# Opening of the first layer rebuilt: hand-ordered prologue for modulation, first h blocks and pair-0 projections, with new PSUM shares and later gate and V projections

A Trainium2 kernel in Tile, reviewed for correctness before it was run.

## The reference

~~~python
import math
import jax, jax.numpy as jnp
from jax import lax
import numpy as np
D_MODEL = 1024
BATCH = 1
SEQ = 1024
DEPTH = 2
CHUNK = 64
Q_BLOCK = 128
N_MIXERS = 2
N_A_LAYERS = (DEPTH + 1) // 2
N_B_LAYERS = DEPTH // 2
FOX_HEADS = 16
FOX_HEAD_DIM = D_MODEL // FOX_HEADS
GLA_HEADS = 4
GLA_DK = D_MODEL // 2
GLA_DV = D_MODEL
GLA_HK = GLA_DK // GLA_HEADS
GLA_HV = GLA_DV // GLA_HEADS
GLA_RANK = 16
GLA_TAU = 16.0
FFN_HIDDEN = int(math.ceil(8 * D_MODEL / 3 / 256) * 256)
N_MOD = 6
EPS = 1e-6
kernel_name = "fox_gla_adaln_hybrid_trunk"
def rms_norm(x, g):
    xf = x.astype(jnp.float32)
    y = xf * lax.rsqrt(jnp.mean(xf * xf, axis=-1, keepdims=True) + EPS)
    return (y * g.astype(jnp.float32)).astype(x.dtype)
def modulate(h, shift, scale):
    return h * (1.0 + scale[:, None, :]) + shift[:, None, :]
def forgetting_attention(h, w_in, b_f, w_out):
    B, S, _ = h.shape
    proj = h @ w_in
    q, k, v, f_logit = jnp.split(proj, [D_MODEL, 2 * D_MODEL, 3 * D_MODEL], axis=-1)
    q = q.reshape(B, S, FOX_HEADS, FOX_HEAD_DIM)
    k = k.reshape(B, S, FOX_HEADS, FOX_HEAD_DIM)
    v = v.reshape(B, S, FOX_HEADS, FOX_HEAD_DIM)
    log_f = jax.nn.log_sigmoid(f_logit.astype(jnp.float32) + b_f.astype(jnp.float32))
    cum = jnp.cumsum(log_f, axis=1).transpose(0, 2, 1)
    scale = FOX_HEAD_DIM ** -0.5
    outs = []
    for blk in range(S // Q_BLOCK):
        qs, qe = blk * Q_BLOCK, (blk + 1) * Q_BLOCK
        logits = jnp.einsum('bqhd,bkhd->bhqk', q[:, qs:qe], k[:, :qe]).astype(jnp.float32) * scale
        logits = logits + cum[:, :, qs:qe, None] - cum[:, :, None, :qe]
        mask = (qs + jnp.arange(Q_BLOCK))[:, None] >= jnp.arange(qe)[None, :]
        logits = jnp.where(mask[None, None], logits, -jnp.inf)
        p = jax.nn.softmax(logits, axis=-1).astype(v.dtype)
        outs.append(jnp.einsum('bhqk,bkhd->bqhd', p, v[:, :qe]))
    o = jnp.concatenate(outs, axis=1).reshape(B, S, D_MODEL)
    return o @ w_out
def gated_linear_attention(h, w_in, w_a2, b_a, g_o, w_out):
    B, S, _ = h.shape
    N = S // CHUNK
    proj = h @ w_in
    q, k, v, r, a_lr = jnp.split(
        proj, [GLA_DK, 2 * GLA_DK, 2 * GLA_DK + GLA_DV, 2 * GLA_DK + 2 * GLA_DV], axis=-1)
    log_alpha = jax.nn.log_sigmoid((a_lr @ w_a2 + b_a).astype(jnp.float32)) / GLA_TAU
    q = (q.astype(jnp.float32) * GLA_HK ** -0.5).reshape(B, N, CHUNK, GLA_HEADS, GLA_HK)
    k = k.astype(jnp.float32).reshape(B, N, CHUNK, GLA_HEADS, GLA_HK)
    v = v.astype(jnp.float32).reshape(B, N, CHUNK, GLA_HEADS, GLA_HV)
    b = jnp.cumsum(log_alpha.reshape(B, N, CHUNK, GLA_HEADS, GLA_HK), axis=2)
    b_last = b[:, :, -1]
    q_in = q * jnp.exp(b)
    k_in = k * jnp.exp(-b)
    A = jnp.einsum('bnthk,bnshk->bnhts', q_in, k_in)
    tril = jnp.tril(jnp.ones((CHUNK, CHUNK), dtype=bool))
    A = jnp.where(tril, A, 0.0)
    o_intra = jnp.einsum('bnhts,bnshv->bnthv', A, v)
    k_dec = k * jnp.exp(b_last[:, :, None] - b)
    kv = jnp.einsum('bnshk,bnshv->bnhkv', k_dec, v)
    def step(state, xs):
        dec, kv_n = xs
        return dec[..., None] * state + kv_n, state
    state0 = jnp.zeros((B, GLA_HEADS, GLA_HK, GLA_HV), jnp.float32)
    _, s_prev = lax.scan(step, state0, (jnp.moveaxis(jnp.exp(b_last), 1, 0), jnp.moveaxis(kv, 1, 0)))
    o_inter = jnp.einsum('bnthk,nbhkv->bnthv', q_in, s_prev)
    o = (o_intra + o_inter).reshape(B, S, GLA_HEADS, GLA_HV)
    o = o * lax.rsqrt(jnp.mean(o * o, axis=-1, keepdims=True) + EPS)
    o = o.reshape(B, S, GLA_DV) * g_o.astype(jnp.float32)
    o = (o * jax.nn.silu(r.astype(jnp.float32))).astype(h.dtype)
    return o @ w_out
def swiglu(h, w_in, w_out):
    gate, up = jnp.split(h @ w_in, 2, axis=-1)
    return (jax.nn.silu(gate) * up) @ w_out
def setup_inputs(seed: int = 0) -> dict:
    key = jax.random.key(seed)
    ks = jax.random.split(key, 20)
    f32 = jnp.float32
    def nrm(k, shape, fan_in, mult=1.0):
        return jax.random.normal(k, shape, f32) * (mult * fan_in ** -0.5)
    D = D_MODEL
    fox_cols = 3 * D + FOX_HEADS
    gla_cols = 2 * GLA_DK + 2 * GLA_DV + GLA_RANK
    return {
        "x": jax.random.normal(ks[0], (BATCH, SEQ, D), f32),
        "c": jax.random.normal(ks[1], (BATCH, D), f32),
        "ada_w": nrm(ks[2], (DEPTH, D, N_MOD * D), D, 0.5),
        "ada_b": 0.01 * jax.random.normal(ks[3], (DEPTH, N_MOD * D), f32),
        "norm1_g": 1.0 + 0.02 * jax.random.normal(ks[4], (DEPTH, D), f32),
        "norm2_g": 1.0 + 0.02 * jax.random.normal(ks[5], (DEPTH, D), f32),
        "ffn_w_in": nrm(ks[6], (DEPTH, D, 2 * FFN_HIDDEN), D),
        "ffn_w_out": nrm(ks[7], (DEPTH, FFN_HIDDEN, D), FFN_HIDDEN),
        "fox_w_in": nrm(ks[8], (N_A_LAYERS, D, fox_cols), D),
        "fox_b_f": jax.random.uniform(ks[9], (N_A_LAYERS, FOX_HEADS), f32, 1.0, 4.0),
        "fox_w_out": nrm(ks[10], (N_A_LAYERS, D, D), D),
        "gla_w_in": nrm(ks[11], (N_B_LAYERS, D, gla_cols), D),
        "gla_w_a2": nrm(ks[12], (N_B_LAYERS, GLA_RANK, GLA_DK), GLA_RANK),
        "gla_b_a": 0.1 * jax.random.normal(ks[13], (N_B_LAYERS, GLA_DK), f32),
        "gla_g_o": 1.0 + 0.02 * jax.random.normal(ks[14], (N_B_LAYERS, GLA_DV), f32),
        "gla_w_out": nrm(ks[15], (N_B_LAYERS, GLA_DV, D), GLA_DV),
        "final_g": 1.0 + 0.02 * jax.random.normal(ks[16], (D,), f32),
    }
def reference(x, c, ada_w, ada_b, norm1_g, norm2_g, ffn_w_in, ffn_w_out,
              fox_w_in, fox_b_f, fox_w_out,
              gla_w_in, gla_w_a2, gla_b_a, gla_g_o, gla_w_out, final_g):
    c_act = jax.nn.silu(c)
    for i in range(DEPTH):
        mod = c_act @ ada_w[i] + ada_b[i]
        sh1, sc1, g1, sh2, sc2, g2 = jnp.split(mod, N_MOD, axis=-1)
        h = modulate(rms_norm(x, norm1_g[i]), sh1, sc1)
        j = i // N_MIXERS
        if i % N_MIXERS == 0:
            y = forgetting_attention(h, fox_w_in[j], fox_b_f[j], fox_w_out[j])
        else:
            y = gated_linear_attention(h, gla_w_in[j], gla_w_a2[j], gla_b_a[j], gla_g_o[j], gla_w_out[j])
        x = x + g1[:, None, :] * y
        h = modulate(rms_norm(x, norm2_g[i]), sh2, sc2)
        x = x + g2[:, None, :] * swiglu(h, ffn_w_in[i], ffn_w_out[i])
    return rms_norm(x, final_g)
_drawn_inputs = setup_inputs
def setup_inputs(seed=0):
    import zlib
    import numpy as np
    out = dict(_drawn_inputs(seed))
    spreads = {}
    factors = {'ada_b': 3.433,
     'norm1_g': 6.463,
     'norm2_g': 6.647,
     'gla_b_a': 5.56,
     'gla_g_o': 8.0,
     'final_g': 2.865}
    for name, (base, spread) in spreads.items():
        noise = np.random.default_rng([zlib.crc32(name.encode()), seed]).standard_normal(out[name].shape)
        drawn = base * np.exp(spread * noise) if base else spread * noise
        out[name] = __import__('jax').numpy.asarray(drawn.astype(out[name].dtype))
    for name, factor in factors.items():
        out[name] = (out[name] * factor).astype(out[name].dtype)
    return out
~~~

## The kernel before

This version passed the check below.

Parts that the change does not touch are left out, as marked.

~~~python
from collections import deque
from contextlib import ExitStack
import concourse.bass as bass
import concourse.tile as tile
from concourse import mybir
from concourse._compat import with_exitstack
from concourse.masks import make_identity
F32 = mybir.dt.float32
FR = mybir.dt.float32r
BF16 = mybir.dt.bfloat16
I32 = mybir.dt.int32
AF = mybir.ActivationFunctionType
ALU = mybir.AluOpType
P = 128
S = 1024
D = 1024
ND = D // P
HALF = 512
FH = 2816
NFH = FH // P
FOX_HEADS = 16
CH = 64
NB = S // (2 * CH)
EPS = 1e-6
NSLOT = 54
class Ring:
# ... lines 27 to 30 left out
    def __call__(self, shape, dtype, name):
# ... lines 32 to 34 left out
        return self.pool.tile(shape, dtype, tag=s, name=f"{name}_{s}_{self.n}")
# ... lines 36 to 39 left out
def trunk(ctx, tc, x, c, ada_w, ada_b, norm1_g, norm2_g, ffn_w_in, ffn_w_out,
# ... lines 41 to 44 left out
    cst = ctx.enter_context(tc.tile_pool(name="cst", bufs=1))
    sm = ctx.enter_context(tc.tile_pool(name="sm", bufs=2))
    big = ctx.enter_context(tc.tile_pool(name="big", bufs=1))
    psp = ctx.enter_context(tc.tile_pool(name="psp", bufs=1, space=bass.MemoryType.PSUM))
    names = [f"s{i}" for i in range(NSLOT)]
    H_SL, names = names[:16], names[16:]
    def ps_rings(*counts):
        r, i = [], 0
        for n in counts:
# ... lines 54 to 63 left out
    class Views:
        def __init__(self, slots, n, shape, nm, dtype=F32):
            self.v = []
            for s in slots:
                t = big.tile([P, n] + shape, dtype, tag=s, name=f"{nm}_{s}")
                self.v += [t[:, i] for i in range(n)]
            self.i = 0
        def __call__(self, *_):
            r = self.v[self.i % len(self.v)]
            self.i += 1
            return r
    def hsl(hf):
        if hf < 2:
            return slice(hf * HALF, (hf + 1) * HALF)
        return slice(hf * 256, (hf + 1) * 256)
    def width(hf):
        return HALF if hf < 2 else 256
    def psl(t, n=1):
        return slice(t * P, (t + n) * P)
    def run(g):
        for _ in g:
            pass
    ENG = {"P": mybir.EngineType.PE, "D": mybir.EngineType.DVE, "A": mybir.EngineType.Activation,
           "G": mybir.EngineType.Pool}
    def weave(a, ta, b, tb, lags=None):
# ... lines 89 to 92 left out
        while a_on or b_on:
# ... lines 94 to 101 left out
            else:
# ... lines 103 to 105 left out
                for e, h in hist.items():
                    if len(h) > lags[e] and h[-1 - lags[e]] is not None:
                        for i in bb[n:]:
                            if i.engine == ENG[e]:
                                tc.add_manual_dep(i, h[-1 - lags[e]].name, mybir.DependencyInfo(
                                    mybir.DependencyClass.NoSync, mybir.DependencyReason.DATA), reason="order")
    ident = cst.tile([P, P], F32, name="ident")
    make_identity(nc, ident)
    identb = cst.tile([P, P], BF16, name="identb")
    nc.vector.tensor_copy(identb, ident)
    ones = cst.tile([P, 1], F32, name="ones")
    nc.vector.memset(ones, 1.0)
    mhalf = cst.tile([P, 8], F32, name="mhalf")
    nc.vector.memset(mhalf, -0.5)
    maskb = cst.tile([P, P], BF16, name="maskb")
    tri = cst.tile([P, P], I32, name="tri")
# ... lines 122 to 142 left out
    def leave_ffn():
        if opr_:
            ws.q = deque(opr_["sg"] + list(opr_["r"].q))
            opr_.clear()
    def load_w(src, name, ws=ws):
        kk, m = src.shape[0] // P, src.shape[1]
        raw = wr([P, kk, m], F32, name)
# ... lines 150 to 158 left out
        for i in range(4):
            cs = slice(i * n // 4, (i + 1) * n // 4)
            (nc.gpsimd if i < 3 else nc.vector).tensor_sub(lo[:, cs], rw[:, cs], hi[:, cs].bitcast(F32))
        return w
    def load_w16(src, name, ws=ws):
        raw = wr([P, 8, 16], F32, name)
        nc.sync.dma_start(raw, src.rearrange("(k p) m -> p k m", p=P))
        w = ws([P, 8, P], FR, name)
        nc.gpsimd.memset(w.bitcast(F32), 0.0)
        split(w[:, :, 0:16], w[:, :, 32:48], raw)
        return w
    def sum16(out, t, ps):
        nc.scalar.copy(t, ps[32:48, :])
        nc.vector.tensor_add(out, ps[0:16, :], t)
    class Weights:
        def __init__(self, loads):
            self.loads = deque(loads)
            self.got = deque()
            self.depth = 3
        def next(self):
            while self.loads and len(self.got) < self.depth:
                f, *a = self.loads.popleft()
                self.got.append(f(*a))
            return self.got.popleft()
    def mm3(ps, ah, al, bh, bl, start, stop):
        nc.tensor.matmul(ps, ah, bh, start=start, stop=False)
        nc.tensor.matmul(ps, ah, bl, start=False, stop=False)
        nc.tensor.matmul(ps, al, bh, start=False, stop=stop)
    def proj(ps, w, hs, hf):
        cs = hsl(hf)
        for k in range(8):
            mm3(ps, w.hi[:, k, :], w.lo[:, k, :], hs[k].hi[:, cs], hs[k].lo[:, cs], k == 0, k == 7)
            yield 0.65
    def proj_tok(ps, w2, hs, t):
        ts_ = psl(t)
        for k in range(8):
            w = w2[k // 4]
            mm3(ps, hs[k].hi[:, ts_], hs[k].lo[:, ts_], w.hi[:, k % 4, :], w.lo[:, k % 4, :], k == 0, k == 7)
            yield 0.33
    acc_sl, s1_sl = names[9:10], names[10:11]
    fl = names[11:]
    acc_r = Ring(big, acc_sl)
    fr = deque(fl)
    take = lambda n: [fr.popleft() for _ in range(n)]
    xr = Ring(big, take(8))
    adr_sl = take(6)
    sqr = Ring(big, take(1))
    yv = Views(take(2), 2, [HALF], "y0")
    mrows = take(4)
    adr = Ring(big, adr_sl + mrows[1:] + acc_sl + s1_sl)
    mrows = Views(mrows[:1], 8, [P], "mrows").v
    wst = Ring(big, take(6))
    par, tp0, mp0 = ps_rings(5, 2, 1)
    xt = [xr([P, D], F32, f"xt{t}") for t in range(8)]
    def load_x(t):
        nc.sync.dma_start(xt[t], x[0, psl(t), :])
    adaw = ada_w.rearrange("l (k p) (j d m) -> l p k j d m", p=P, j=6, m=P)
    araw = {}
    def load_ada0(d):
        for kh in range(2):
            t = adr([P, 4, 2, P], F32, f"adas{d}{kh}")
            for j in range(2):
                nc.sync.dma_start(t[:, :, j, :], adaw[0, :, 4 * kh:4 * kh + 4, j, d, :])
            araw[(d, kh)] = t
    load_x(0)
    rows2 = mrows[1][0:32]
    nc.vector.memset(rows2, 0.0)
    nc.sync.dma_start(rows2[0:8, :], c.rearrange("o (j p) -> (o j) p", p=P))
    nc.sync.dma_start(rows2[8:16, :], gla_g_o.rearrange("o (j p) -> (o j) p", p=P))
    nc.sync.dma_start(rows2[16:20, :], gla_b_a.rearrange("o (j p) -> (o j) p", p=P))
    nc.sync.dma_start(rows2[20:28, :], final_g.rearrange("(j p) -> j p", p=P))
    load_x(1)
    rows = mrows[0]
    nc.sync.dma_start(rows[0:96, :], ada_b.rearrange("l (j p) -> (l j) p", p=P))
    nc.sync.dma_start(rows[96:112, :], norm1_g.rearrange("l (j p) -> (l j) p", p=P))
    nc.sync.dma_start(rows[112:128, :], norm2_g.rearrange("l (j p) -> (l j) p", p=P))
    load_x(2)
    load_x(3)
    load_ada0(0)
    bf = cst.tile([16, 1], F32, name="bf")
    nc.sync.dma_start(bf, fox_b_f.rearrange("o h -> h o"))
    W = fox_w_in[0]
    wf = load_w16(W[:, 3 * D:3 * D + 16], "fw", wst)
    wq0 = load_w(W[:, 0:P], "wq0", wst)
    wk0 = load_w(W[:, D:D + P], "wk0", wst)
    load_ada0(1)
    load_ada0(2)
    vps = mp0([P, 160], F32, "vps")
    nc.tensor.transpose(vps[:, P:P + 32], rows2, ident[0:32, 0:32])
    nc.tensor.transpose(vps[:, 0:P], rows, ident)
    vec = cst.tile([P, 160], F32, name="vec")
    cact = cst.tile([P, 8], F32, name="cact")
    nc.scalar.activation(cact, vps[:, P:P + 8], AF.Silu)
    nc.vector.tensor_copy(vec, vps)
    gocol = lambda k: vec[:, P + 8 + k: P + 9 + k]
    fgcol = lambda k: vec[:, P + 20 + k: P + 21 + k]
    bacol = lambda k: vec[:, P + 16 + k: P + 17 + k]
    modc = cst.tile([P, 2, 6, 8], F32, name="modc")
    amul = cst.tile([P, 2, 2, 8], F32, name="amul")
# ... lines 258 to 261 left out
    def make_a(l, i, ks=slice(0, 8)):
        j = 1 if i == 0 else 4
        g0 = 96 + i * 16 + l * 8
        nc.vector.scalar_tensor_tensor(amul[:, l, i, ks], modc[:, l, j, ks], 1.0,
                                       vec[:, g0:g0 + 8][:, ks], op0=ALU.add, op1=ALU.mult)
    def ada_steps(l, j, acc_of, raw_of, w):
        steps = deque((c0, k) for c0 in range(0, D, w) for k in range(8))
        got = deque()
        def load():
            if steps:
                c0, k = steps.popleft()
                raw = raw_of([P, w], F32, f"ada{l}{j}{c0}{k}")
                nc.sync.dma_start(raw, ada_w[l, psl(k), j * D + c0:j * D + c0 + w])
                got.append(raw)
        for c0 in range(0, D, w):
            acc = acc_of([P, w], F32, f"acc{l}{j}{c0}")
            for k in range(8):
                if w == D or c0 == k == 0:
                    load()
                raw = got.popleft()
                if w < D:
                    load()
                    yield ADA_A
                    if k == 0:
                        nc.scalar.mul(acc, raw, cact[:, 0:1])
                    else:
                        nc.scalar.mul(raw, raw, cact[:, k:k + 1])
                        nc.gpsimd.tensor_add(acc, acc, raw)
                    yield ADA_B
                    continue
                for q in range(0, w, 256):
                    cs = slice(q, q + 256)
                    if k == 0:
                        nc.vector.tensor_scalar(acc[:, cs], raw[:, cs], cact[:, 0:1], None, op0=ALU.mult)
                    else:
                        nc.vector.scalar_tensor_tensor(acc[:, cs], raw[:, cs], cact[:, k:k + 1], acc[:, cs],
                                                       op0=ALU.mult, op1=ALU.add)
                yield 1.0
            if w < D:
                yield ADA_B
            n, b = w // P, c0 // P
            mp = pj([P, n], F32, f"mp{l}{j}{c0}")
            for k in range(n):
                nc.tensor.matmul(mp[:, k:k + 1], acc[:, psl(k)], ones, start=True, stop=True)
            o = l * 48 + j * 8 + b
            nc.vector.tensor_add(modc[:, l, j, b:b + n], mp, vec[:, o:o + n])
            for i, jj in ((0, 1), (1, 4)):
                if j == jj:
                    make_a(l, i, slice(b, b + n))
        yield 1.0
    class Pace:
# ... lines 313 to 315 left out
        def __call__(self, t):
            self.at += t
            while self.q and self.at >= 0:
                w = next(self.q[0], None)
                if w is None:
                    self.q.popleft()
# ... lines 322 to 328 left out
    ada0, ada1 = Pace(), Pace()
    def ada1_queue(js, acc, raws_, w):
        r = Cycle(raws_)
        for j in js:
            ada1.q.append(ada_steps(1, j, lambda *_: acc, r, w))
    mk = mrows[2]
    nc.vector.memset(mk, 0.0)
    nc.gpsimd.affine_select(out=mk, in_=mk, pattern=[[-1, P]], compare_op=ALU.is_ge,
                            fill=1e30, base=0, channel_multiplier=1)
    nc.vector.tensor_copy(maskb, mk)
    mk2 = mrows[3]
    nc.vector.memset(mk2, 1.0)
    nc.gpsimd.affine_select(out=mk2, in_=mk2, pattern=[[1, P]], compare_op=ALU.is_ge,
                            fill=0.0, base=0, channel_multiplier=-1)
    nc.vector.tensor_copy(tri, mk2)
    ssx = cst.tile([P, 8], F32, name="ssx")
    rstd = cst.tile([P, 8], F32, name="rstd")
    def new_h(nm):
        return [Pair(big.tile([P, S], FR, tag=H_SL[2 * k], name=f"{nm}h{k}"),
                     big.tile([P, S], FR, tag=H_SL[2 * k + 1], name=f"{nm}l{k}")) for k in range(8)]
    hT = new_h("h0")
    def ss_half(hf):
        for t in range(4 * hf, 4 * hf + 4):
            sq = sqr([P, D], BF16, f"sq{t}")
            nc.scalar.activation(sq, xt[t], AF.Square, accum_out=ssx[:, t:t + 1])
        cs = slice(4 * hf, 4 * hf + 4)
        nc.vector.tensor_scalar(rstd[:, cs], ssx[:, cs], 1.0 / D, EPS, op0=ALU.mult, op1=ALU.add)
        nc.gpsimd.tensor_tensor(rstd[:, cs], rstd[:, cs], mhalf[:, 0:4], op=ALU.pow)
        for t in range(4 * hf, 4 * hf + 4):
            r = rstd[:, t:t + 1]
            if hf == 0 and t % 2 == 0:
                nc.vector.tensor_scalar(xt[t], xt[t], r, None, op0=ALU.mult)
            elif hf == 0 and t == 1:
                nc.scalar.activation(xt[t], xt[t], AF.Copy, scale=r)
            else:
                nc.gpsimd.tensor_scalar(xt[t], xt[t], r, 1.0, op0=ALU.mult, op1=ALU.mult)
    VLAG, XD = 1, 4
    NPE = (4, 4, 4, 0, 0, 0, 0, 0)
    def ada0_mod(d):
        npe = NPE[d]
        mp = mp0([P, 2], F32, f"mp{d}")
        part = lambda k: araw[(d, k // 4)][:, k % 4]
        for j in range(2):
            for k in range(npe):
                nc.tensor.matmul(mp[:, j:j + 1], part(k)[:, j, :], cact[:, k:k + 1], start=k == 0 and j == 0,
                                 stop=k == 7 and j == 1)
        if npe < 8:
            acc = sm.tile([P, 2, P], F32, tag="t1k", name=f"acc0{d}")
        for k in range(npe, 8):
            if k == npe:
                nc.vector.tensor_scalar(acc, part(k), cact[:, k:k + 1], None, op0=ALU.mult)
            else:
                nc.vector.scalar_tensor_tensor(acc, part(k), cact[:, k:k + 1], acc, op0=ALU.mult, op1=ALU.add)
        for j in range(2 if npe < 8 else 0):
            nc.tensor.matmul(mp[:, j:j + 1], acc[:, j, :], ones, start=npe == 0, stop=npe == 0 or j == 1)
        nc.vector.tensor_add(modc[:, 0, 0:2, d], mp, vec[:, d:d + 16:8])
        make_a(0, 0, slice(d, d + 1))
    def h_block(d, hf):
        tp = tp0([P, HALF], F32, f"xp{d}{hf}")
        for i in range(4):
            nc.tensor.transpose(tp[:, psl(i)], xt[4 * hf + i][:, psl(d)], ident)
        y = yv()
        nc.scalar.activation(y, tp, AF.Identity, scale=acol(0, 0, d), bias=mcol(0, 0, d))
        hi, lo = hT[d].hi[:, hsl(hf)], hT[d].lo[:, hsl(hf)]
        nc.scalar.copy(hi, y)
        (nc.gpsimd if d % 2 == 1 else nc.vector).tensor_sub(lo, y, hi.bitcast(F32))
    def first_acc(hf):
        return [(w, par([P, HALF], F32, f"{nm}s{hf}")) for nm, w in (("f", wf), ("q", wq0), ("k", wk0))]
    def first_k(d, hf, acc):
        ps = acc[0][1]
        nc.tensor.matmul(ps, wf[:, d, :], hT[d].hi[:, hsl(hf)], start=d == 0, stop=False)
        nc.tensor.matmul(ps, wf[:, d, :], hT[d].lo[:, hsl(hf)], start=False, stop=d == 7)
        for w, ps in acc[1:]:
            mm3(ps, w.hi[:, d, :], w.lo[:, d, :], hT[d].hi[:, hsl(hf)], hT[d].lo[:, hsl(hf)], d == 0, d == 7)
    def last_ins():
        return nc.cur_bb.bb.instructions[-1]
    sp_ins, rb_ins = [], []
    LATE1 = 7
    GK = (2, 6)
    SPM, RBM = (3, 4)
    def rms_cols(ss, nm, psr, n=4):
        sp = psr([P, n], F32, f"sp{nm}")
        for t in range(n):
            for i, q in enumerate(ss):
                nc.tensor.matmul(sp[:, t:t + 1], q[:, psl(t)], ones, start=i == 0, stop=i == len(ss) - 1)
        sp_ins.append(last_ins())
        rs = sm.tile([P, n], F32, tag="rs", name=f"rs{nm}")
        nc.vector.tensor_scalar(rs, sp, 1.0 / D, EPS, op0=ALU.mult, op1=ALU.add)
        nc.gpsimd.tensor_tensor(rs, rs, mhalf[:, 0:n], op=ALU.pow)
        return rs
    def rms_rows(ss, nm, psr):
        rs = rms_cols(ss, nm, psr)
        rb = psr([P, HALF], F32, f"rb{nm}")
        for t in range(4):
            nc.tensor.matmul(rb[:, psl(t)], rs[:, t:t + 1].to_broadcast([P, P]), ident, start=True, stop=True)
        rb_ins.append(last_ins())
        return rb
    def norm_half(xs, ss, hs, l, hf, psr, tmp):
        rb = rms_rows(ss, f"{l}0{hf}", psr)
        gates = [(SPM, sp_ins[-1]), (RBM, last_ins())]
        cs = hsl(hf)
        for k in range(8):
            y = tmp()
            hi, lo = hs[k].hi[:, cs], hs[k].lo[:, cs]
            if k % 2 == 0:
                nc.vector.scalar_tensor_tensor(y, xs[k][:, cs], acol(l, 0, k), rb, op0=ALU.mult, op1=ALU.mult)
                nc.scalar.activation(hi, y, AF.Identity, bias=mcol(l, 0, k))
                nc.vector.scalar_tensor_tensor(lo, y, mcol(l, 0, k), hi.bitcast(F32),
                                               op0=ALU.add, op1=ALU.subtract)
            else:
                nc.vector.tensor_mul(y, xs[k][:, cs], rb)
                nc.scalar.activation(y, y, AF.Identity, scale=acol(l, 0, k), bias=mcol(l, 0, k))
                nc.scalar.copy(hi, y)
                nc.gpsimd.tensor_sub(lo, y, hi.bitcast(F32))
        return gates
    class SumSq:
        def __init__(self, v, hf, late):
            w = slice(256 * (hf % 2), 256 * (hf % 2) + 256) if hf > 1 else slice(0, HALF)
            self.v = [v[i][:, w] for i in ((1, 3, 2, 5, 7, 6, 3, 4) if hf else range(8))]
            self.late = late
            self.roots = {0: [self.v[0]], 8: [self.v[0]], 7: [self.v[0], self.v[4], self.v[6], self.v[7]],
                          5: [self.v[0], self.v[4], self.v[5], self.v[6], self.v[7]]}[self.late]
        def __call__(self, m, xk):
            v = self.v
            nc.scalar.activation(v[m], xk, AF.Square)
            if self.late == 0:
                if m:
                    nc.vector.tensor_add(v[0], v[0], v[m])
# ... lines 457 to 473 left out
    SC = -(64 ** -0.5)
    qk_at = {}
    def qk_tiles(p):
# ... lines 477 to 484 left out
        return {nm: big.tile([P, S], FR, tag=sl, name=f"{nm}{p}") for nm, sl in at.items()}
    def q_evac(ps, t, hf):
        cs = hsl(hf)
        QA, QB = t["QA"], t["QB"]
# ... lines 489 to 494 left out
    def k_evac(ps, t, hf):
        cs = hsl(hf)
        KA, KB, KLA, KLB = t["KA"], t["KB"], t["KLA"], t["KLB"]
# ... lines 498 to 512 left out
    NPR = NFH // 2
    OD, OC = 3, 3
    RAWT = ("T3", "T4")
    GROUPS = [(kind, i) for i in range(NPR) for kind in (0, 1)]
    OGROUPS = [(2 + c_, i) for c_ in range(OC) for i in range(4)]
    def op_tile(shape, nm):
        return opr_["r"]([P, 2] + shape, FR, nm)
    def as_pair(t):
        return Pair(t[:, 0], t[:, 1])
    def depth(gr):
        return 4 if gr[0] < 2 else OD
    def op_raw(l, gr, abs_, ring=0):
# ... lines 525 to 571 left out
    def op_out(l, k0, kc, m0, i):
# ... lines 573 to 575 left out
        t = op_tile([kc, mw], f"oo{l}{k0}{m0}")
        nc.scalar.copy(t[:, 0], raw)
        (nc.gpsimd if i == 2 else nc.vector).tensor_sub(t[:, 1], raw, t[:, 0].bitcast(F32))
        return as_pair(t)
    def op_first(l, gr, ab, *loads):
# ... lines 581 to 584 left out
    def ffn_loads(l):
# ... lines 586 to 591 left out
        gs = GROUPS[1:] + OGROUPS
        for a, n in zip(gs, gs[1:] + [None]):
            first, then = ((n, four[:2]),), ((n, four[2:]),)
            if n is None:
# ... lines 596 to 613 left out
    loads += ffn_loads(0)
    loads += v_loads(Wg, 1024) + [(load_w16, Wg[:, 3072:3088], "aw")]
    for h in range(4):
        if h:
            loads += v_loads(Wg, 1024 + h * 256)
        qk_ = w_loads(Wg, 512 + h * P) + w_loads(Wg, h * P)
        r_ = w_loads(Wg, 2048 + 2 * h * P) + w_loads(Wg, 2048 + (2 * h + 1) * P)
        loads += qk_ + r_ if h else r_[:1] + qk_ + r_[1:]
    loads += out_loads(gla_w_out[0], 0, 4) + 2 * out_loads(gla_w_out[0], 4, 4)
    loads += ffn_loads(1)
    feed = Weights(loads)
    zt = lpr([16, S], F32, "zt")
    ze = lpr([16, S], F32, "ze")
    cum = lpr([16, S], F32, "cum")
    qkt = {0: qk_tiles(0)}
    vts = {}
    wvs = {}
    def first_evac(hf, acc):
        cs = hsl(hf)
        f = zt[:, cs]
        sum16(f, ze[:, cs], acc[0][1])
        nc.scalar.activation(ze[:, cs], f, AF.Abs, bias=bf)
        nc.vector.tensor_scalar(zt[:, cs], f, bf, 0.0, op0=ALU.add, op1=ALU.min)
        nc.scalar.activation(ze[:, cs], ze[:, cs], AF.Exp, scale=-1.0)
        if hf:
            nc.scalar.activation(ze, ze, AF.Ln, bias=1.0)
            nc.vector.tensor_sub(zt, zt, ze)
            nc.vector.tensor_tensor_scan(cum, zt, zt, 0.0, ALU.add, ALU.bypass)
            nc.sync.dma_start(cum_d, cum)
            load_cum(0)
            load_cum(1)
        q_evac(acc[1][1], qkt[0], hf)
        k_evac(acc[2][1], qkt[0], hf)
    def v_split(g, tp, ps):
        v = vring([P, 2, 4, 2, 64], FR, f"v{g}{tp}")
        src = ps.rearrange("p t (h d) -> p t h d", h=4)
        for i in range(2):
            split(v[:, i, :, 0, :], v[:, i, :, 1, :], src[:, i])
        vts[g].append(v)
    cums = {}
    def load_cum(h):
        cums[h] = cumr([P, S], F32, f"cum{h}")
        nc.sync.dma_start(cums[h], cum_d[h].partition_broadcast(P))
    vts[0] = []
    ss_half(0)
    acc = first_acc(0)
    vacc = [par([P, 2, 256], F32, f"vps0{tp}") for tp in range(2)]
    def first_v(d):
        wv = wvs[0][d // 4]
        for tp in range(2):
            for i in range(2):
                ts_ = psl(2 * tp + i)
                p_, a_ = vacc[tp][:, i, :], (hT[d].hi[:, ts_], hT[d].lo[:, ts_])
                nc.tensor.matmul(p_, a_[0], wv.hi[:, d % 4, :], start=d == 0 and i == 0, stop=False)
                nc.tensor.matmul(p_, a_[0], wv.lo[:, d % 4, :], start=False, stop=False)
                nc.tensor.matmul(p_, a_[1], wv.hi[:, d % 4, :], start=False, stop=d == 7 and i == 1)
    def pre(d):
        ada0_mod(d)
        if d + 3 < 8:
            load_ada0(d + 3)
        h_block(d, 0)
    pre(0)
    for d in range(8):
        if d == 0:
            feed.depth = 1
            wvs[0] = [feed.next()]
        if d == 2:
            wvs[0].append(feed.next())
        if d < 7:
            pre(d + 1)
        first_k(d, 0, acc)
        if d >= VLAG:
            first_v(d - VLAG)
        if d == XD:
            for t in range(4, 8):
                load_x(t)
            ss_half(1)
    for d in range(8 - VLAG, 8):
        first_v(d)
    first_evac(0, acc)
    acc = first_acc(1)
    for tp in range(2):
        v_split(0, tp, vacc[tp])
    h_block(0, 1)
    for d in range(8):
        if d < 7:
            h_block(d + 1, 1)
        first_k(d, 1, acc)
    first_evac(1, acc)
    def v_half(g, half):
        if g not in vts:
            vts[g] = []
        if g not in wvs:
            wvs[g] = [feed.next(), feed.next()]
        for tp in range(2 * half, 2 * half + 2):
            ps = pj([P, 2, 256], F32, f"vps{g}{tp}")
            for i in range(2):
                yield from proj_tok(ps[:, i, :], wvs[g], hT, 2 * tp + i)
            v_split(g, tp, ps)
        if g or half:
            del wvs[g]
    def qk_proj(p, i):
        if i == 0:
            qkt[p] = qk_tiles(p)
        wt = feed.next()
        feed.depth = 3
        for hf in range(2):
            ps = pj([P, HALF], F32, f"qk{i}{p}{hf}")
            yield from proj(ps, wt, hT, hf)
            (k_evac if i else q_evac)(ps, qkt[p], hf)
        ada0(3.0)
    oTs = {}
    def scores(u):
        p, a, g = u
        t = qkt[p]
        Qs, K1, KL = (t["QA"], t["KA"], t["KLA"]) if a == 0 else (t["QB"], t["KB"], t["KLB"])
        cm = cums[2 * p + a]
# ... lines 731 to 735 left out
        st = sm.tile([P, 2, 4], F32, tag="st", bufs=4, name=f"st{p}{a}{g}")
        for qi in range(2):
            qb = 2 * g + qi
            qs, lp, Wd, mcur = psl(qb), lps[qi], (qb + 1) * P, 3e38
            cuts = (0, 384, 640) if Wd == 640 else (0, Wd) if Wd <= HALF else (0, HALF, Wd)
            for n_, (k0, k1) in enumerate(zip(cuts, cuts[1:])):
                ps = sr([P, k1 - k0], F32, f"s{p}{a}{qb}{k0}")
                diag = k1 == Wd
                nc.tensor.matmul(ps, Qs[:, qs], K1[:, k0:k1], start=True, stop=False)
                nc.tensor.matmul(ps, Qs[:, qs], KL[:, k0:k1], start=False, stop=not diag)
                if diag:
                    nc.tensor.matmul(ps[:, k1 - k0 - P:], identb, maskb, start=False, stop=True)
                mnew = st[:, qi, n_:n_ + 1]
                nc.vector.tensor_tensor_reduce(lp[:, k0:k1], ps, cm[:, k0:k1], 1.0, mcur,
                                               ALU.add, ALU.min, mnew)
                mcur = mnew
                yield max(0.22, 0.00085 * (k1 - k0))
            nc.scalar.activation(lp, lp, AF.Exp, bias=mcur, scale=-1.0, accum_out=st[:, qi, 2:3])
            nc.vector.reciprocal(st[:, qi, 3:4], st[:, qi, 2:3])
            nc.gpsimd.tensor_scalar(lp, lp, st[:, qi, 3:4], 1.0, op0=ALU.mult, op1=ALU.mult)
        return lps
    def outputs(u, lps):
# ... lines 758 to 762 left out
        def trans(b):
# ... lines 764 to 766 left out
            for jj in range(2):
                for qi in range(2):
                    if last and jj == 1 and qi == 0:
                        continue
                    i = 2 if last and jj == 1 else 2 * jj + qi
                    nc.tensor.transpose(tp[:, i, :], lps[qi][:, psl(2 * b + jj)], ident)
            pt = ptr([P, 2, 4, P], FR, f"pt{p}{a}{g}{b}")
            split(pt[:, 0, 0:n, :], pt[:, 1, 0:n, :], tp[:, 0:n, :])
            pts.append(pt)
        def pv(b):
            last = b == g
            for jj in range(2):
                j = 2 * b + jj
                lv = vt[j // 2][:, j % 2, vh].rearrange("p a d -> p (a d)")
                for hl in range(2):
                    if last and jj == 1:
                        nc.tensor.matmul(ops[:, P:], lv, pts[b][:, hl, 2, :], start=False, stop=hl == 1)
                    else:
                        nc.tensor.matmul(ops, lv, pts[b][:, hl, 2 * jj:2 * jj + 2, :],
                                         start=j == 0 and hl == 0, stop=False)
        for b in range(g + 1):
            trans(b)
# ... lines 789 to 796 left out
        ot = sm.tile([64, 256], F32, tag="t1k", name=f"ot{p}{a}{g}")
        nc.scalar.copy(ot, ops[64:128, :])
        nc.vector.tensor_add(oTs[p][a * 64:(a + 1) * 64, g * 256:(g + 1) * 256], ops[0:64, :], ot)
    ORDER = (0, 3, 1, 2)
    LAGS = dict(P=18)
    pending = [None]
    def finish(u, lps):
# ... lines 804 to 806 left out
        yield from outputs(u, lps)
        if (a, g) == (1, ORDER[-1]) and (p < 7 or "oT" in dbg):
            nc.sync.dma_start(oT_d[p], oTs[p])
    def attention(p):
        for a in range(2):
            for g in ORDER:
                u = (p, a, g)
                lps = yield from scores(u)
                if pending[0] is not None:
                    yield from finish(*pending[0])
                pending[0] = (u, lps)
        if p == 7:
            yield from finish(*pending[0])
    def chain(*gs):
        for g in gs:
            yield from g
    for j in (2, 3, 4, 5):
        ada0.q.append(ada_steps(0, j, acc_r, wr, D))
    run(v_half(0, 1))
    for p in range(7):
        parts = [qk_proj(p + 1, 0), qk_proj(p + 1, 1)]
        if p < 6:
            parts.insert(1, v_half(p // 2 + 1, p % 2))
        weave(attention(p), 23.0, chain(*parts), 31.0 if p < 6 else 20.8, LAGS)
        load_cum(2 * p + 2)
        load_cum(2 * p + 3)
    ada0.flush()
    def dump(name, tiles):
        if name in dbg:
            for k in range(8):
                nc.sync.dma_start(dbg[name][k], tiles[k])
    def dump_d(name, src):
        if name in dbg:
            for k in range(8):
                t_ = wr([P, S], F32, f"dump{name}{k}")
                nc.sync.dma_start(t_, src[k])
                nc.sync.dma_start(dbg[name][k], t_)
    def reload_h(src_d, hs, k, nm):
        raw = wr([P, S], F32, f"{nm}{k}")
        nc.sync.dma_start(raw, src_d[k])
        split(hs[k].hi, hs[k].lo, raw)
    def out_chunk(k0, kc, hs, xs, l, j, nm, halves, after=None, before=None, mt=2, behind=None):
        for m in range(8):
            if before is not None:
                yield from before(m)
            if m % mt == 0:
                wt = feed.next()
            ms = psl(m % mt)
            for hf in halves:
                cs = hsl(hf)
                ps = pj([P, width(hf)], F32, f"{nm}{k0}{m}{hf}p")
                for k in range(kc):
                    with ExitStack() as es:
                        for m_, ins in behind or ():
                            if m >= m_ and k == 0:
                                es.enter_context(tc.issue_after(ins))
                        mm3(ps, wt.hi[:, k, ms], wt.lo[:, k, ms], hs[k0 + k].hi[:, cs], hs[k0 + k].lo[:, cs],
                            k == 0, k == kc - 1)
                    yield 0.65
                nc.vector.scalar_tensor_tensor(xs[m][:, cs], ps, mcol(l, j, m), xs[m][:, cs],
                                               op0=ALU.mult, op1=ALU.add)
                if after is not None:
                    after(m, hf)
    def last_chunk(k0, kc, hs, xs, l, j, nm, v, norm, mt=2, each=None, meanwhile=None):
        behind = None
        for hf in (0, 2, 3) if each else (0, 1):
            sq = SumSq(v, hf, (0 if each else LATE1) if hf else 8)
            def after(m, h_, sq=sq):
                sq(m, xs[m][:, hsl(h_)])
                if each:
                    each(m, h_)
                if meanwhile:
                    meanwhile()
            run(out_chunk(k0, kc, hs, xs, l, j, f"{nm}{hf}", (hf,), after,
                          mt=mt, behind=behind))
            behind = norm(hf, sq.roots)
# ... lines 883 to 885 left out
    xs = [big.tile([P, S], F32, tag=x_slots[k], name=f"x0_{k}") for k in range(8)]
# ... lines 887 to 915 left out
    def ffn(l, oh, xs, slots, nm, mid, norm_end, each=None):
# ... lines 917 to 919 left out
        def block(name, sl):
            b[name] = [big.tile([P, 2, HALF], FR, tag=sl[k], name=f"{name}{l}{k}") for k in range(4)]
# ... lines 922 to 930 left out
        ds = sm.tile([P, 4], F32, tag="ds", name=f"ds{l}")
# ... lines 932 to 985 left out
        NST = OC * OD
# ... lines 987 to 1008 left out
        BN = {(0, 0): "B11", (0, 1): "B12", (1, 0): "B21", (1, 1): "B22"}
# ... lines 1010 to 1032 left out
        TMP = {(0, 0): 0, (0, 1): 1, (1, 1): 2, (1, 0): 0}
# ... lines 1034 to 1043 left out
        def prod(w, t):
# ... lines 1045 to 1050 left out
            return ps
        def add(G, key, ps, src=None):
            d = dest(G, key)
            nc.vector.tensor_add(d, d if src is None else dest(G, src), ps)
# ... lines 1055 to 1101 left out
        NSP = len(tsl) - 7 * OD
# ... lines 1103 to 1106 left out
        ONAMES = ("B11", "T1", "T2", "T3", "B21", "T4", "B22")
        FIRST = (3, 4, 5, 6, 0, 1, 2, 11, 12, 13, 14, 7, 8, 9, 10, 15, 16, 17, 18, 19, 20)
        def part(c_):
# ... lines 1110 to 1120 left out
            for j, n in enumerate(order):
                nm_, k = at(n)
                t = tiles[nm_][k] = big.tile([P, 2, HALF], FR, tag=tsl[(7 * OD * c_ + n) % len(tsl)],
# ... lines 1124 to 1133 left out
        def last_part():
            sl = slots["hid"] + slots["b"][4:8]
            for i in range(4):
                m = NFH - 4 + i
                h = hp[m] = Pair(big.tile([P, S], FR, tag=sl[2 * i], name=f"hh{l}{m}"),
                                 big.tile([P, S], FR, tag=sl[2 * i + 1], name=f"hl{l}{m}"))
# ... lines 1140 to 1180 left out
        for i in range(4):
            zs[i] = big.tile([P, 2, HALF], F32, tag=slots["to"][i], name=f"z{l}{i}")
        for c_ in range(OC):
# ... lines 1184 to 1186 left out
            for i in range(4):
# ... lines 1188 to 1190 left out
                if last and i == 3:
                    feed.depth = 3
                def p_(j):
                    ps = prod(feed.next(), o[c_][ONAMES[j]])
                    if last:
# ... lines 1196 to 1221 left out
                V = nc.vector if i == 3 else nc.gpsimd
# ... lines 1223 to 1259 left out
    ADA_A, ADA_B = 6.0, 3.0
# ... lines 1261 to 1281 left out
    ADA_A, ADA_B = 2.5, 1.0
# ... lines 1283 to 1289 left out
    S_t = big.tile([P, 2, 2, 256], FR, tag=s_slot, name="S_t")
    on_t = big.tile([P, 2, 2, 256], F32, tag=on_slot, name="on_t")
    QS = 128 ** -0.5
# ... lines 1293 to 1295 left out
    w2t = big.tile([P, 2, 512], FR, tag=wslot, name="w2t")
# ... lines 1297 to 1299 left out
    aT = big.tile([P, S], FR, tag=aslot, name="aT")
    nc.vector.memset(aT.bitcast(F32), 0.0)
    def a_body(aw, hf, bt):
# ... lines 1303 to 1310 left out
        nc.vector.tensor_sub(aT[32:48, cs], a, aT[0:16, cs].bitcast(F32))
    def gv_body(h, wv, tp):
        ps = pj([P, 2, 256], F32, f"gv{h}{tp}")
        for i in range(2):
# ... lines 1315 to 1332 left out
    def gate_body(h, bt=None):
# ... lines 1334 to 1341 left out
        cols = sm.tile([P, 4, NB], F32, tag="dec", name=f"dec{h}")
# ... lines 1343 to 1386 left out
    def head_back(h, kin, qt, t2, dec, vt, gs, need):
# ... lines 1388 to 1406 left out
        def state(n):
# ... lines 1408 to 1410 left out
            Sn = sm.tile([P, 256], F32, tag="t1k", name=f"Sf{h}{n}")
# ... lines 1412 to 1432 left out
        for g in range(2):
# ... lines 1434 to 1439 left out
            for half in range(2):
                o = opr([P, 2, 256], F32, f"go{h}{g}{half}")
                sst = sm.tile([P, 2], F32, tag="gss", name=f"gss{h}{g}{half}")
                for i2 in range(2):
# ... lines 1444 to 1455 left out
                    junk = sm.tile([P, 256], BF16, tag="junk", name=f"junk{h}{pr}")
# ... lines 1457 to 1520 left out
    xs = [big.tile([P, S], F32, tag=x_slots[k], name=f"x1_{k}") for k in range(8)]
# ... lines 1522 to 1562 left out
_INS = ["x", "c", "ada_w", "ada_b", "norm1_g", "norm2_g", "ffn_w_in", "ffn_w_out",
        "fox_w_in", "fox_b_f", "fox_w_out", "gla_w_in", "gla_w_a2", "gla_b_a",
        "gla_g_o", "gla_w_out", "final_g"]
_OUTS = [((1, 1024, 1024), "float32")]
def kernel(**inputs):
# ... lines 1568 to 1574 left out
    for name in _INS:
        a = _np.ascontiguousarray(inputs[name])
        arrays[f"in_{name}_dram"] = a
        args.append(nc.dram_tensor(f"in_{name}_dram", a.shape, _mybir.dt.from_np(a.dtype), kind="ExternalInput").ap())
    for i, (shape, dtype) in enumerate(_OUTS):
        dt = _mybir.dt.from_np(_np.dtype(dtype))
        args.append(nc.dram_tensor(f"out_{i}_dram", shape, dt, kind="ExternalOutput").ap())
# ... lines 1582 to 1587 left out
~~~

## The change

The prologue, which computes the layer-0 modulation, the transposed and modulated activations and the first q/k projections, is put in a fixed program order on PE, DVE, Activation and Pool. Both sequence halves of q and k accumulate in four PSUM banks, so the second half can start while the first is finishing. The forget-gate projection and its log-sigmoid move to the end and run once over the full width, and V for the first group goes through the ordinary `v_half` path. Later modulation work on DVE is queued behind the last prologue instruction so that it does not take DVE time early.

~~~diff
--- before.py
+++ after.py
@@ -207,9 +207,9 @@
     mrows = take(4)
     adr = Ring(big, adr_sl + mrows[1:] + acc_sl + s1_sl)
     mrows = Views(mrows[:1], 8, [P], "mrows").v
     wst = Ring(big, take(6))
-    par, tp0, mp0 = ps_rings(5, 2, 1)
+    par, tp0, mp0 = ps_rings(4, 3, 1)
     xt = [xr([P, D], F32, f"xt{t}") for t in range(8)]
     def load_x(t):
         nc.sync.dma_start(xt[t], x[0, psl(t), :])
     adaw = ada_w.rearrange("l (k p) (j d m) -> l p k j d m", p=P, j=6, m=P)
@@ -234,16 +234,9 @@
     nc.sync.dma_start(rows[112:128, :], norm2_g.rearrange("l (j p) -> (l j) p", p=P))
     load_x(2)
     load_x(3)
     load_ada0(0)
-    bf = cst.tile([16, 1], F32, name="bf")
-    nc.sync.dma_start(bf, fox_b_f.rearrange("o h -> h o"))
     W = fox_w_in[0]
-    wf = load_w16(W[:, 3 * D:3 * D + 16], "fw", wst)
-    wq0 = load_w(W[:, 0:P], "wq0", wst)
-    wk0 = load_w(W[:, D:D + P], "wk0", wst)
-    load_ada0(1)
-    load_ada0(2)
     vps = mp0([P, 160], F32, "vps")
     nc.tensor.transpose(vps[:, P:P + 32], rows2, ident[0:32, 0:32])
     nc.tensor.transpose(vps[:, 0:P], rows, ident)
     vec = cst.tile([P, 160], F32, name="vec")
@@ -291,9 +284,10 @@
                     continue
                 for q in range(0, w, 256):
                     cs = slice(q, q + 256)
                     if k == 0:
-                        nc.vector.tensor_scalar(acc[:, cs], raw[:, cs], cact[:, 0:1], None, op0=ALU.mult)
+                        with tc.issue_after(held[0]):
+                            nc.vector.tensor_scalar(acc[:, cs], raw[:, cs], cact[:, 0:1], None, op0=ALU.mult)
                     else:
                         nc.vector.scalar_tensor_tensor(acc[:, cs], raw[:, cs], cact[:, k:k + 1], acc[:, cs],
                                                        op0=ALU.mult, op1=ALU.add)
                 yield 1.0
@@ -353,54 +347,58 @@
             nc.scalar.activation(sq, xt[t], AF.Square, accum_out=ssx[:, t:t + 1])
         cs = slice(4 * hf, 4 * hf + 4)
         nc.vector.tensor_scalar(rstd[:, cs], ssx[:, cs], 1.0 / D, EPS, op0=ALU.mult, op1=ALU.add)
         nc.gpsimd.tensor_tensor(rstd[:, cs], rstd[:, cs], mhalf[:, 0:4], op=ALU.pow)
-        for t in range(4 * hf, 4 * hf + 4):
-            r = rstd[:, t:t + 1]
-            if hf == 0 and t % 2 == 0:
-                nc.vector.tensor_scalar(xt[t], xt[t], r, None, op0=ALU.mult)
-            elif hf == 0 and t == 1:
-                nc.scalar.activation(xt[t], xt[t], AF.Copy, scale=r)
-            else:
-                nc.gpsimd.tensor_scalar(xt[t], xt[t], r, 1.0, op0=ALU.mult, op1=ALU.mult)
-    VLAG, XD = 1, 4
-    NPE = (4, 4, 4, 0, 0, 0, 0, 0)
-    def ada0_mod(d):
-        npe = NPE[d]
+    def scale_x(t):
+        r = rstd[:, t:t + 1]
+        if t in (0, 2):
+            nc.vector.tensor_scalar(xt[t], xt[t], r, None, op0=ALU.mult)
+        elif t in (1, 5):
+            nc.scalar.activation(xt[t], xt[t], AF.Copy, scale=r)
+        else:
+            nc.gpsimd.tensor_scalar(xt[t], xt[t], r, 1.0, op0=ALU.mult, op1=ALU.mult)
+    NPE = (4, 4, 4, 2, 2, 0, 0, 0)
+    def ada0_mp(d):
         mp = mp0([P, 2], F32, f"mp{d}")
+        for j in range(2):
+            for k in range(NPE[d]):
+                nc.tensor.matmul(mp[:, j:j + 1], araw[(d, k // 4)][:, k % 4, j, :], cact[:, k:k + 1],
+                                 start=k == 0 and j == 0, stop=False)
+        return mp
+    def ada0_acc(d):
         part = lambda k: araw[(d, k // 4)][:, k % 4]
-        for j in range(2):
-            for k in range(npe):
-                nc.tensor.matmul(mp[:, j:j + 1], part(k)[:, j, :], cact[:, k:k + 1], start=k == 0 and j == 0,
-                                 stop=k == 7 and j == 1)
-        if npe < 8:
-            acc = sm.tile([P, 2, P], F32, tag="t1k", name=f"acc0{d}")
-        for k in range(npe, 8):
-            if k == npe:
+        acc = sm.tile([P, 2, P], F32, tag="t1k", name=f"acc0{d}")
+        for k in range(NPE[d], 8):
+            if k == NPE[d]:
                 nc.vector.tensor_scalar(acc, part(k), cact[:, k:k + 1], None, op0=ALU.mult)
             else:
                 nc.vector.scalar_tensor_tensor(acc, part(k), cact[:, k:k + 1], acc, op0=ALU.mult, op1=ALU.add)
-        for j in range(2 if npe < 8 else 0):
-            nc.tensor.matmul(mp[:, j:j + 1], acc[:, j, :], ones, start=npe == 0, stop=npe == 0 or j == 1)
+        return acc
+    def ada0_out(d, mp, acc):
+        for j in range(2):
+            nc.tensor.matmul(mp[:, j:j + 1], acc[:, j, :], ones, start=NPE[d] == 0, stop=NPE[d] == 0 or j == 1)
         nc.vector.tensor_add(modc[:, 0, 0:2, d], mp, vec[:, d:d + 16:8])
         make_a(0, 0, slice(d, d + 1))
-    def h_block(d, hf):
+    def x_trans(d, hf):
         tp = tp0([P, HALF], F32, f"xp{d}{hf}")
         for i in range(4):
             nc.tensor.transpose(tp[:, psl(i)], xt[4 * hf + i][:, psl(d)], ident)
+        return tp
+    def h_block(d, hf, tp):
         y = yv()
         nc.scalar.activation(y, tp, AF.Identity, scale=acol(0, 0, d), bias=mcol(0, 0, d))
         hi, lo = hT[d].hi[:, hsl(hf)], hT[d].lo[:, hsl(hf)]
         nc.scalar.copy(hi, y)
-        (nc.gpsimd if d % 2 == 1 else nc.vector).tensor_sub(lo, y, hi.bitcast(F32))
-    def first_acc(hf):
-        return [(w, par([P, HALF], F32, f"{nm}s{hf}")) for nm, w in (("f", wf), ("q", wq0), ("k", wk0))]
-    def first_k(d, hf, acc):
-        ps = acc[0][1]
-        nc.tensor.matmul(ps, wf[:, d, :], hT[d].hi[:, hsl(hf)], start=d == 0, stop=False)
-        nc.tensor.matmul(ps, wf[:, d, :], hT[d].lo[:, hsl(hf)], start=False, stop=d == 7)
-        for w, ps in acc[1:]:
+        (nc.gpsimd if hf else nc.vector).tensor_sub(lo, y, hi.bitcast(F32))
+    def first_qk(d, hf):
+        for w, ps in zip((wq0, wk0), acc0[hf]):
             mm3(ps, w.hi[:, d, :], w.lo[:, d, :], hT[d].hi[:, hsl(hf)], hT[d].lo[:, hsl(hf)], d == 0, d == 7)
+    def first_f(hf):
+        ps = psp.tile([P, HALF], F32, tag=f"b{4 + hf}", name=f"fs{hf}")
+        for d in range(8):
+            nc.tensor.matmul(ps, wf[:, d, :], hT[d].hi[:, hsl(hf)], start=d == 0, stop=False)
+            nc.tensor.matmul(ps, wf[:, d, :], hT[d].lo[:, hsl(hf)], start=False, stop=d == 7)
+        return ps
     def last_ins():
         return nc.cur_bb.bb.instructions[-1]
     sp_ins, rb_ins = [], []
     LATE1 = 7
@@ -627,24 +625,20 @@
     cum = lpr([16, S], F32, "cum")
     qkt = {0: qk_tiles(0)}
     vts = {}
     wvs = {}
-    def first_evac(hf, acc):
-        cs = hsl(hf)
-        f = zt[:, cs]
-        sum16(f, ze[:, cs], acc[0][1])
-        nc.scalar.activation(ze[:, cs], f, AF.Abs, bias=bf)
-        nc.vector.tensor_scalar(zt[:, cs], f, bf, 0.0, op0=ALU.add, op1=ALU.min)
-        nc.scalar.activation(ze[:, cs], ze[:, cs], AF.Exp, scale=-1.0)
-        if hf:
-            nc.scalar.activation(ze, ze, AF.Ln, bias=1.0)
-            nc.vector.tensor_sub(zt, zt, ze)
-            nc.vector.tensor_tensor_scan(cum, zt, zt, 0.0, ALU.add, ALU.bypass)
-            nc.sync.dma_start(cum_d, cum)
-            load_cum(0)
-            load_cum(1)
-        q_evac(acc[1][1], qkt[0], hf)
-        k_evac(acc[2][1], qkt[0], hf)
+    def gates(fs):
+        for hf in range(2):
+            sum16(zt[:, hsl(hf)], ze[:, hsl(hf)], fs[hf])
+        nc.scalar.activation(ze, zt, AF.Abs, bias=bf)
+        nc.vector.tensor_scalar(zt, zt, bf, 0.0, op0=ALU.add, op1=ALU.min)
+        nc.scalar.activation(ze, ze, AF.Exp, scale=-1.0)
+        nc.scalar.activation(ze, ze, AF.Ln, bias=1.0)
+        nc.vector.tensor_sub(zt, zt, ze)
+        nc.vector.tensor_tensor_scan(cum, zt, zt, 0.0, ALU.add, ALU.bypass)
+        nc.sync.dma_start(cum_d, cum)
+        load_cum(0)
+        load_cum(1)
     def v_split(g, tp, ps):
         v = vring([P, 2, 4, 2, 64], FR, f"v{g}{tp}")
         src = ps.rearrange("p t (h d) -> p t h d", h=4)
         for i in range(2):
@@ -653,54 +647,66 @@
     cums = {}
     def load_cum(h):
         cums[h] = cumr([P, S], F32, f"cum{h}")
         nc.sync.dma_start(cums[h], cum_d[h].partition_broadcast(P))
-    vts[0] = []
-    ss_half(0)
-    acc = first_acc(0)
-    vacc = [par([P, 2, 256], F32, f"vps0{tp}") for tp in range(2)]
-    def first_v(d):
-        wv = wvs[0][d // 4]
-        for tp in range(2):
-            for i in range(2):
-                ts_ = psl(2 * tp + i)
-                p_, a_ = vacc[tp][:, i, :], (hT[d].hi[:, ts_], hT[d].lo[:, ts_])
-                nc.tensor.matmul(p_, a_[0], wv.hi[:, d % 4, :], start=d == 0 and i == 0, stop=False)
-                nc.tensor.matmul(p_, a_[0], wv.lo[:, d % 4, :], start=False, stop=False)
-                nc.tensor.matmul(p_, a_[1], wv.hi[:, d % 4, :], start=False, stop=d == 7 and i == 1)
-    def pre(d):
-        ada0_mod(d)
-        if d + 3 < 8:
-            load_ada0(d + 3)
-        h_block(d, 0)
-    pre(0)
-    for d in range(8):
-        if d == 0:
-            feed.depth = 1
-            wvs[0] = [feed.next()]
-        if d == 2:
-            wvs[0].append(feed.next())
-        if d < 7:
-            pre(d + 1)
-        first_k(d, 0, acc)
-        if d >= VLAG:
-            first_v(d - VLAG)
-        if d == XD:
-            for t in range(4, 8):
-                load_x(t)
-            ss_half(1)
-    for d in range(8 - VLAG, 8):
-        first_v(d)
-    first_evac(0, acc)
-    acc = first_acc(1)
-    for tp in range(2):
-        v_split(0, tp, vacc[tp])
-    h_block(0, 1)
-    for d in range(8):
-        if d < 7:
-            h_block(d + 1, 1)
-        first_k(d, 1, acc)
-    first_evac(1, acc)
+    LATE_H = {4: (0, 1), 5: (2, 3), 6: (4, 5), 7: (6, 7)}
+    feed.depth = 1
+    with tc.manual_schedule(engines={ENG[e] for e in "PDAG"}):
+        ss_half(0)
+        for t in range(4):
+            scale_x(t)
+        mp = ada0_mp(0)
+        wq0 = load_w(W[:, 0:P], "wq0", wst)
+        wk0 = load_w(W[:, D:D + P], "wk0", wst)
+        load_ada0(1)
+        load_x(4)
+        load_x(5)
+        load_ada0(2)
+        load_x(6)
+        load_x(7)
+        load_ada0(3)
+        tp = x_trans(0, 0)
+        acc = ada0_acc(0)
+        ada0_out(0, mp, acc)
+        h_block(0, 0, tp)
+        acc0 = [[par([P, HALF], F32, f"{nm}s{hf}") for nm in "qk"] for hf in range(2)]
+        late = []
+        for d in range(8):
+            if d + 4 < 8:
+                load_ada0(d + 4)
+            if d < 7:
+                mp = ada0_mp(d + 1)
+                tp = x_trans(d + 1, 0)
+                acc = ada0_acc(d + 1)
+            first_qk(d, 0)
+            if d < 7:
+                ada0_out(d + 1, mp, acc)
+                h_block(d + 1, 0, tp)
+            if d == 2:
+                ss_half(1)
+            if d == 3:
+                for t in range(4, 8):
+                    scale_x(t)
+                bf = cst.tile([16, 1], F32, name="bf")
+                nc.sync.dma_start(bf, fox_b_f.rearrange("o h -> h o"))
+            if d == 5:
+                wf = load_w16(W[:, 3 * D:3 * D + 16], "fw", wst)
+                wvs[0] = [feed.next()]
+            if d == 7:
+                q_evac(acc0[0][0], qkt[0], 0)
+                k_evac(acc0[0][1], qkt[0], 0)
+            for e in LATE_H.get(d, ()):
+                h_block(e, 1, x_trans(e, 1))
+                late.append(e)
+                if len(late) > 1:
+                    first_qk(late[-2], 1)
+        first_qk(7, 1)
+        fs = [first_f(hf) for hf in range(2)]
+        wvs[0].append(feed.next())
+        q_evac(acc0[1][0], qkt[0], 1)
+        k_evac(acc0[1][1], qkt[0], 1)
+        gates(fs)
+        held = [next(i for i in reversed(nc.cur_bb.bb.instructions) if i.engine == ENG["D"])]
     def v_half(g, half):
         if g not in vts:
             vts[g] = []
         if g not in wvs:
@@ -821,8 +827,9 @@
         for g in gs:
             yield from g
     for j in (2, 3, 4, 5):
         ada0.q.append(ada_steps(0, j, acc_r, wr, D))
+    run(v_half(0, 0))
     run(v_half(0, 1))
     for p in range(7):
         parts = [qk_proj(p + 1, 0), qk_proj(p + 1, 1)]
         if p < 6:
~~~

## The check

The check is the build for the chip, then a run in the instruction-level simulator with its race detector on. The run must end, and the outputs must be finite and agree with the reference within bounds. The ways it can end:

A. it passes
B. a data race: two accesses to the same memory (SBUF, PSUM or DRAM) that nothing orders, a PSUM bank conflict among them
C. a semaphore race: a wait that different increments can meet, or an increment or clear that is not ordered with a wait and can change what the wait sees
D. deadlock or hang: instructions wait on each other for ever, whether the build finds the cycle, the simulator stops, or the run times out
E. NaN or inf turns up in an output or on the way
F. wrong values: finite, but they differ from the reference by more than the check allows
G. a read of memory that was never written or still holds another tile's data, or an access out of bounds
H. the build refuses the kernel: no space, an operand or instruction that the hardware rules do not allow, or a check of the builder such as low-precision accumulation
I. the chip stops the program with an error

## The review, before the run

The greatest risk is slot order. With four engines held to code order, a tile whose first write precedes the last access of the previous tile in its slot could stop the build.

**PSUM.**
- `ps_rings(4, 3, 1)` still sums to eight. `acc0` takes exactly the four `par` banks, one per (q/k, half), so the interleaved halves never share a bank.
- `tp0` hands out 16 tiles over three banks. At most one is pending when the next is transposed, because each `h_block` precedes the second-next `x_trans`.
- `first_f` asks for tags `b4` and `b5` directly. If the hidden `ps_rings` numbers its tags `b0` to `b7`, these are `tp0` banks. Their last tiles are number 15 (`x_trans(7, 1)`) and number 13, both read by `h_block` earlier in the code. Other tag names would need two more banks and the build would refuse.
- The single `mp0` bank is written by `ada0_mp(d + 1)` only after `ada0_out(d)` has read the previous tile. With NPE 4 or 2, only j=0, k=0 starts the group. Column 1 then finds its bit clear and overwrites, the rule the Trainium skill's "PSUM — Partial Sum Buffer" gives. No other matmul touches that bank before `ada0_out`. With NPE 0, each column starts and stops in one matmul.

**`adr` ring.** It has 6+3+1+1 = 11 slots, two per load.
- Load 4 takes slots 8 and 9, load 5 takes 10 and 0, load 6 takes 1 and 2, load 7 takes 3 and 4.
- The old holders are d=0, d=0/1 and d=1/2. Their readers stand before `load_ada0(d + 4)` at d=1, 2 and 3. Safe.

**`wst` and `wr`.** wq0, wk0 and wf still take five of six `wst` slots. The `wr` call count before the first qk load is unchanged.

**Early reuse of x and ring slots.** `q_evac(acc0[0][0], qkt[0], 0)` at d=7 writes the pair-0 tiles while xt[4..7], `yv` and `wst` are still needed. The old `first_evac(0, acc)` also ran before `h_block(0, 1)` and the second-half projections, so those tiles cannot sit in these slots. xt[0..3], `adr` and `sqr` are finished by then in both versions. `zt`, `ze`, `cum` and the V tiles are now written later than before.

**Second-half order.** `LATE_H` appends e=0..7, with `first_qk(late[-2], 1)` giving 0..6 and `first_qk(7, 1)` closing. Start falls on d=0 and stop on d=7. Statistics come at d=2, scaling at d=3 and the first late transpose at d=4. The modulation for e exists by then.

**Gates.** `sum16` fills both halves of `zt` before Abs reads them. min(x,0) − ln(1+exp(−|x|)) is unchanged. `bf` is loaded at d=3, and wf's padding columns are zeroed by `load_w16`.

**V.** `v_half(0, 0)` creates `vts[0]` and keeps `wvs[0]`; `v_half(0, 1)` deletes it. There are four appends in tp order 0..3. Two feed pops are consumed, as before. The two extra `pj` tiles only take two more turns of that ring.

**`held`.** It is the last DVE instruction of the block, the scan in `gates`. `ada_steps` runs only after it is bound, and the edge points forward, so it closes no cycle. Raw loads for those steps are later in tag order than every prologue load, so waiting raws cannot starve the prologue. `nc.cur_bb.bb.instructions` and `.engine` are already used in `last_ins` and `weave`.

**Deadlock overall.** Every data and slot edge found runs forward in code order, and the fixed order per engine is code order. SP stays free to schedule, but a DMA depends only on earlier code.

**Races and numerics.** All accesses go through tracked tiles, and `cum_d` is written and read as before. Moving two products to PE for d=3, 4 only changes fp32 summation order.

Least trust goes to `tc.manual_schedule(engines=...)`, whose rules are not visible here, together with the literal `b4`/`b5` tags and the hidden slot map of `qk_tiles`.

Chances: A 75%, B 3%, C 1%, D 9%, E 1%, F 3%, G 2%, H 5%, I 1%.

Forecast: A

## The result

The version passed the check. It also gave the right result on a Trainium2 chip.

## Why

The version passed, so what follows explains why the riskiest places hold. Runs with a part left out are not shown.

**Four accumulators.** `acc0` takes four tiles from `ps_rings(4, 3, 1)`, one bank per (q/k, half). Both halves are open at once. `late` holds two entries at d=4, so `first_qk(late[-2], 1)` writes half 1 there, while half 0 closes only with `first_qk(7, 0)` at d=7.

With three `par` banks, the k tile of half 1 would take the bank of the q tile of half 0. Its first write stands on PE at d=4. The holder's release is `q_evac(acc0[0][0], qkt[0], 0)` at d=7, which needs `first_qk(7, 0)`, later on the same fixed PE order. That would be a cycle (not run).

**The modulation bank.** `ada0_mp` starts only at `start=k == 0 and j == 0`, and `ada0_out` adds to both columns later. Column 1's first product finds its bit clear and overwrites.

Had each j started its own group, the start for j=1 would have cleared column 0's bits. On a chip, `ada0_out` would then have overwritten column 0 and lost the products of the first `NPE[d]` k steps (not run). The rule is in the Trainium skill's page "PSUM — Partial Sum Buffer". For NPE 0 both columns start and stop in one matmul, and clearing bits leaves the data in place.

The next `ada0_mp(d + 1)` comes after `ada0_out(d, …)` has read the bank, in code order.

**Transposes and the gate banks.** Counting from 0, `x_trans` makes tiles 0 to 15 in three banks. Each `h_block` reads its tile before the next `x_trans` in code order. If the hidden ring numbers its tags in sequence, `b4` and `b5` were last held by tiles 15 and 13. Both are read by `h_block` before `first_f` runs.

**Modulation loads.** The `adr` ring has 6+3+1+1 = 11 slots and each load takes two. Load 5 returns to slot 0, load 6 takes 1 and 2, and load 7 takes 3 and 4. The readers of the old contents, `ada0_mp` and `ada0_acc` for d=0, 1 and 2, all stand in code before the load that overwrites them.

**Statistics before scaling.** `ss_half(1)` at d=2 reads the unscaled `xt[4..7]`. `scale_x(t)` at d=3 scales them in place, and the first half-1 transpose is at d=4. Scaling first would have read columns 4 to 7 of `rstd` before `ss_half(1)` writes them (not run).

**Gates and V.** `gates` fills both halves of `zt` before the full-width Abs, and the scan comes after the subtraction. `run(v_half(0, 0))` precedes `run(v_half(0, 1))`, so `vts[0]` is appended in tp order. `if g or half: del wvs[g]` keeps the weights for the second call. Swapped calls would delete them first and take two further entries from `feed` (not run).

**The held edge.** `held` is the last DVE instruction of the block, the scan. `ada_steps` bodies run only after it is bound, so every edge points forward.

**Not settled.** The rules of `manual_schedule`, the numbering inside `ps_rings` and the slot map of `qk_tiles` are not printed. The pass shows that they fit this order, not by what margin.

## On a chip

The chip run gave the right result, so nothing wrong was left for it to show here. The Trainium skill's PSUM page says data and written-bits persist from one kernel to the next. In the printed code each rebuilt PSUM group opens with a start in its bank, which makes it independent of that state.

## The review in hindsight

The forecast was right. What decided it was walking the main reused resources in code order under the fixed engine order: four `par` banks for four open accumulators, the `adr` slots load by load, the transposed tiles, and the single start in the modulation bank.

One step was weaker than it read. "The old `first_evac(0, acc)` also ran before `h_block(0, 1)` … so those tiles cannot sit in these slots" took the old code order as binding. The old prologue was not under `manual_schedule`, and the half-1 `h_block` calls did not depend on `first_evac(0, acc)`, so the scheduler could have moved them ahead of the evacuation. The old pass therefore did not prove that the pair-0 tiles avoid the slots of `xt[4..7]` or `yv`. The new pass shows that whatever slots those tiles hold fit the new order; it does not show which slots they are.

The phrase "at most one is pending" was looser than the code. Each `h_block` precedes the very next `x_trans`, so in code order none is pending at that point.

## What to carry to other kernels

When engines are held to code order, check every bank and slot for a last access of the old tile that stands after the first write of the new one, since that can close a cycle. A pass under free scheduling does not rule this out. When two accumulations are interleaved, count the banks open at once. When two columns share a PSUM bank on the same partitions and are both added to later, let only the first matmul there carry the start.
